# A change to a kernel

A Trainium2 kernel in raw Bass. Each change is traced through the code before it is run; then its result is given, and at the end why.

## The inputs

From the reference program:

~~~python
D_MODEL = 1024
BATCH = 1
SEQ = 256
DEPTH = 2
N_META = 16
ATT_BLOCK = 128
ATT_HEADS = 16
ATT_HEAD_DIM = 64
DN_HEADS = 8
DN_HEAD_DIM = 128
DN_CONV = 4
DN_CHUNK = 64
FFN_DIM = 2816
FFN_CONV = 3
N_ATTN_LAYERS = (DEPTH + 1) // 2
N_DN_LAYERS = DEPTH // 2
ATT_HD = ATT_HEADS * ATT_HEAD_DIM
DN_HD = DN_HEADS * DN_HEAD_DIM
ATT_IN = 4 * ATT_HD + ATT_HEADS
DN_IN = 4 * DN_HD + 2 * DN_HEADS
EPS = 1e-6
NEG = -1e30
N_A = DEPTH // 2
N_B = DEPTH - N_A
H_A = 16
NOPE_A = 64
ROPE_A = 32
V_A = 64
Q_LORA = 768
KV_LORA = 256
WIDTH_A = H_A * V_A
QBLOCK = 128
H_B = 16
HD_B = 64
WIDTH_B = H_B * HD_B
MOBA_BLOCK = 256
MOBA_TOPK = 3
QCHUNK = 8
THETA = 10000.0
LN_EPS = 1e-5
RMS_EPS = 1e-6
ALPHA = (2 * DEPTH) ** 0.25
BETA = (8 * DEPTH) ** (-0.25)
_drawn_inputs = setup_inputs
def setup_inputs(seed=0):
    out = dict(first_inputs(seed))
    for name, value in second_inputs(seed + 1).items():
        if name != "x":
            out[name + "_2"] = value
    return out
def setup_inputs(seed=0):
    import zlib
    import numpy as np
    out = dict(_drawn_inputs(seed))
    spreads = {}
    factors = {'mla_q_norm_2': 8.0, 'mla_kv_norm_2': 8.0}
    for name, (base, spread) in spreads.items():
        noise = np.random.default_rng([zlib.crc32(name.encode()), seed]).standard_normal(out[name].shape)
        drawn = base * np.exp(spread * noise) if base else spread * noise
        out[name] = __import__('jax').numpy.asarray(drawn.astype(out[name].dtype))
    for name, factor in factors.items():
        out[name] = (out[name] * factor).astype(out[name].dtype)
    return out
~~~

## The kernel

This version passes the check below. Parts that the changes do not touch are left out, as marked.

~~~python
from contextlib import ExitStack
import numpy as np
import concourse.bass as bass
from concourse import mybir
F32 = mybir.dt.float32
F32R = mybir.dt.float32r
ALU = mybir.AluOpType
ACT = mybir.ActivationFunctionType
AX = mybir.AxisListType.X
P = 128
D = 1024
KT = D // P
# ... lines 13 to 17 left out
FT = FFN // P
# ... lines 19 to 22 left out
TP = C * NC
# ... lines 24 to 114 left out
CHUNKS = {"attn": [8 * P] * 4, "out": [8 * P] * 4, "up": [8 * P] * 4, "down": [6 * P, 6 * P, 5 * P, 5 * P],
          "mla": [QL * P, QL * P, 2 * KVL * P, 8 * P], "s16": [2 * 16 + 112] * 4, "s64": [2 * 64 + 64] * 4,
          "s128": [2 * P] * 4}
STREAM = [("w_forget", "s16", 1), ("w_attn", "attn", PAIRS), ("w_attn_out", "out", 2), ("w_up0", "up", FT // 2),
          ("w_down0", "down", KT), ("w_beta_a", "s64", 1), ("w_dn", "attn", DNH), ("w_dn_out", "out", 2),
          ("w_up1", "up", FT // 2), ("w_down1", "down", KT), ("w_latent", "out", 2), ("w_k_rope", "s128", 1),
          ("w_mla", "mla", PAIRS), ("w_mla_out", "out", 2), ("w_moba", "attn", PAIRS), ("w_moba_out", "out", 2)]
KIND = {name: kind for name, kind, _ in STREAM}
# ... lines 123 to 134 left out
        before = self.base + self.n
# ... lines 136 to 140 left out
def wait(eng, sem, value):
    if not isinstance(value, int) or value > 0:
        eng.wait_ge(sem, value)
def build(nc, x, table, params, w, out):
# ... lines 145 to 151 left out
    with ctx:
# ... lines 153 to 156 left out
        banks = ctx.enter_context(nc.psum_tensor("banks", [P, 8, 512], F32))
        bank = [banks[:, i, :] for i in range(8)]
# ... lines 159 to 204 left out
        hi_done, lo_done, chunk_used = sem("hi_done"), sem("lo_done"), sem("chunk_used")
# ... lines 206 to 209 left out
        h_ready, m_ready = sem("h_ready"), sem("m_ready")
# ... lines 211 to 302 left out
        out_names = [n for n, kind, _ in STREAM if kind in ("out", "down")]
# ... lines 304 to 306 left out
        def chunk_width(name, q):
            return CHUNKS[KIND[name]][q]
        def split_hi(act, name, u, q):
            n, wd = chunk(name, u, q), chunk_width(name, q)
            act.wait_ge(loaded[q], u * 16 + 16 * (unit0[name] + 1))
            if unit0[name] or not isinstance(u, int) or u:
                act.wait_ge(chunk_used, n - 3)
            nc.scalar.activation(w_hi[:, q, 0:wd], raw[:, q, 0:wd], ACT.Copy).then_inc(hi_done, 1)
        def split_lo(dve, name, u, q):
# ... lines 316 to 319 left out
        def following(name, u):
            if isinstance(u, int) and u == UNITS[name] - 1:
# ... lines 322 to 325 left out
        def product(dst, q, w0, src, k, cols, first, last, m_cols=P):
            c0, c1 = cols
            hi, lo = w_hi[:, q, w0:w0 + m_cols], w_lo[:, q, w0:w0 + m_cols]
            nc.tensor.matmul(dst, hi, src[0][:, k, c0:c1], start=first, stop=False)
            nc.tensor.matmul(dst, hi, src[1][:, k, c0:c1], start=False, stop=False)
            return nc.tensor.matmul(dst, lo, src[0][:, k, c0:c1], start=False, stop=last)
        @block.sync
        def _(sp):
# ... lines 334 to 338 left out
            for name, kind, n in STREAM:
                def load(u):
                    w0 = 0
                    for q in range(4):
                        wd = chunk_width(name, q)
                        if unit0[name] or not isinstance(u, int) or u:
# ... lines 345 to 350 left out
                if name == "w_dn_out":
# ... lines 352 to 413 left out
        def rms_root(act, name, count, cols, dst, where=7, e="rms_row"):
            act.wait_ge(sq_used, sq0[name] + dict(REDUCE)[name])
            n_t = width(cols)
            nc.scalar.activation(dst[:, 0:n_t], bank[where][:, 0:n_t], ACT.Sqrt,
                                 bias=eps[e], scale=float(ROW * ROW) / count).then_inc(root_done, 1)
        def invert_root(dve, name, cols, src, dst):
            dve.wait_ge(root_done, root_no[name])
            nc.vector.reciprocal(dst[:, 0:width(cols)], src[:, 0:width(cols)]).then_inc(inverse_done, 1)
# ... lines 422 to 440 left out
        def x_split_act(act, src, cols, base, ready):
            for j in range(KT):
                act.wait_ge(ready[0], ready[1] + j + 1)
                nc.scalar.activation(x_hi[:, j, cols[0]:cols[1]], src[:, j, cols[0]:cols[1]], ACT.Copy).then_inc(xh_ready, 1)
# ... lines 445 to 471 left out
        def out_part(pe, wname, norm, src, cols, first_wait, mean, j, ks):
            c0, c1 = cols
            if ks[0] == 0:
                if j >= 4:
                    pe.wait_ge(z_ready if mean else sq_ready, (ZB[wname] if mean else sq0[norm]) + j - 3)
                weights_here(pe, wname, j // 4, j % 4)
# ... lines 478 to 483 left out
        def out_add(pe, wname, norm, cols, mean, j):
# ... lines 485 to 488 left out
            pe.wait_ge(z_ready, ZB[wname] + j + 1)
# ... lines 490 to 492 left out
        def tail_pe(pe, f, wname, norm, cols, mean):
# ... lines 494 to 496 left out
            def part(j, k0, k1):
                out_part(pe, wname, norm, o_op, cols, o_wait, mean, j, range(k0, k1))
            def add(j):
                out_add(pe, wname, norm, cols, mean, j)
# ... lines 501 to 513 left out
            for j in range(3):
                part(j, last, KT)
            part(3, 4, KT)
            add(0)
            part(4, 0, KT)
            add(1)
            add(2)
            part(5, 0, KT)
            add(3)
            add(4)
            part(6, 0, KT)
            add(5)
            part(7, 0, KT)
            add(6)
            add(7)
        def out_pe(pe, wname, norm, src, src_tiles, cols, first_wait, mean=False):
            down = src_tiles == FT
            c0, c1 = cols
            def tile(j, jr):
                if not down:
                    out_part(pe, wname, norm, src, cols, first_wait, mean, j, range(KT))
                    return
                if jr >= 2 or not isinstance(j, int):
                    pe.wait_ge(z_ready if mean else sq_ready, (ZB[wname] if mean else sq0[norm]) + j - 1)
                k = 0
                for q in range(4):
                    weights_here(pe, wname, j, q)
                    for t_ in range(chunk_width(wname, q) // P):
                        if isinstance(j, int) and j == 0:
                            first_wait(pe, k)
                        mm = product(bank[4 + jr % 2][:, c0:c1], q, t_ * P, src, k, cols, k == 0, k == src_tiles - 1)
                        k += 1
                    mm.then_inc(chunk_used, 1)
            def add(j, static=None):
                if mean:
                    pe.wait_ge(z_ready, ZB[wname] + j + 1)
                    mm = nc.tensor.matmul(bank[7][:, c0:c1], ones, m[:, j, c0:c1], start=j == 0, stop=j == KT - 1)
                    if j == KT - 1:
                        mm.then_inc(sum_done, 1)
                else:
                    sum_tile(pe, norm, j, KT, cols, static_j=static)
            if down:
                tile(0, 0)
                tile(1, 1)
                add(0)
                with pe.Fori(1, KT // 2) as i:
                    for r in range(2):
                        tile(i * 2 + r, r)
                        add(i * 2 + (r - 1), static=(r - 1) % 2)
                add(KT - 1)
            else:
                for j in range(KT):
                    tile(j, j)
                    if j:
                        add(j - 1)
                add(KT - 1)
        ZB = {"w_mla_out": 0, "w_moba_out": 8}
        def out_tile_done(wname, j):
            if KIND[wname] == "down":
                return chunk(wname, j, 3) + 1
            return chunk(wname, j // 4, j % 4) + 1 if isinstance(j, int) else chunk(wname, 0, 0) + j + 1
        def out_splits(eng, split, wname):
            def step(j):
                if KIND[wname] == "down":
                    f_ = following(wname, j)
                    for q in range(4):
                        split(eng, *f_, q)
                elif isinstance(j, int):
                    f_ = following(wname, j // 4)
                    if f_:
                        split(eng, *f_, j % 4)
            return step
        def out_act(act, wname, norm, cols):
            c0, c1 = cols
            split = out_splits(act, split_hi, wname)
            def tile(j, r):
                dst = bank[4 + r if "down" in wname else j % 4]
                if KIND[wname] == "down":
                    split(j)
                refill_first = KIND[wname] != "down" and j < 4
# ... lines 594 to 604 stand in the diff
            if KIND[wname] == "down":
                with act.Fori(1, KT // 2 - 1) as i:
                    for r in range(2):
                        tile(i * 2 + r, r)
                tile(KT - 2, 0)
                prime(act, norm)
                tile(KT - 1, 1)
            else:
                for j in range(2, KT):
                    if j == KT - 1:
# ... lines 615 to 620 stand in the diff
                with dve.Fori(0, KT - 1) as j:
# ... lines 622 to 628 stand in the diff
            c0, c1 = META, T
            for j in range(KT):
                dve.wait_ge(chunk_used, out_tile_done(wname, j))
                nc.vector.scalar_tensor_tensor(m[:, j, c0:c1], h[:, j, c0:c1], ALPHA, bank[j % 4][:, c0:c1],
                                               ALU.mult, ALU.add).then_inc(z_ready, 1)
                split(j)
            dve.wait_ge(sum_done, n_ln)
            st(nc.vector.tensor_scalar(root2[:, c0:c1], bank[7][:, c0:c1], 1.0 / D, None, ALU.mult))
            st.settle()
            dve.wait_ge(z_ready, ZB[wname] + KT)
            for j in range(KT):
                nc.vector.tensor_tensor(m[:, j, c0:c1], m[:, j, c0:c1], root2[:, c0:c1],
                                        ALU.subtract).then_inc(m_ready, 1)
            invert_root(dve, f"var{n_ln}", (c0, c1), root, rstd)
            dve.wait_ge(m_ready, MB_LN[n_ln] + KT)
            g0 = (n_ln - 1) * KT
            for j in range(KT + 2):
                if j < KT:
                    nc.vector.scalar_tensor_tensor(grouped(m[:, j, c0:c1]), grouped(m[:, j, c0:c1]),
                                                   pr("ln_g")[:, g0 + j:g0 + j + 1], spread_of((c0, c1)),
                                                   ALU.mult, ALU.mult).then_inc(ln_scaled, 1)
                if j >= 2 and n_ln == 1:
                    dve.wait_ge(h_ready, 4 * KT + j - 1)
                    x_split_dve(dve, h, (c0, c1), X_BASE["ln1"], j - 2)
        MB_LN = {1: 4 * KT, 2: 5 * KT}
        def ln_act(act, wname, n_ln):
            c0, c1 = META, T
            split = out_splits(act, split_hi, wname)
            for j in range(KT):
                split(j)
            prime(act, f"var{n_ln}")
            for j in range(KT):
                act.wait_ge(m_ready, MB_LN[n_ln] + j + 1)
                square(act, m[:, j, c0:c1], f"var{n_ln}", j, (c0, c1))
            rms_root(act, f"var{n_ln}", D, (c0, c1), root, where=3, e="ln_row")
            g0 = (n_ln - 1) * KT
            for j in range(KT):
                act.wait_ge(ln_scaled, g0 + j + 1)
                bias = pr("ln_b")[:, g0 + j:g0 + j + 1]
                nc.scalar.activation(h[:, j, c0:c1], m[:, j, c0:c1], ACT.Identity, bias=bias).then_inc(h_ready, 1)
                if n_ln == 1:
                    nc.scalar.activation(x_hi[:, j, c0:c1], m[:, j, c0:c1], ACT.Identity, bias=bias).then_inc(xh_ready, 1)
        SCALE = {0: 0.125, 1: 96 ** -0.5, 2: 0.125}
        def blocks(f):
            return BLK_A if f == 0 else BLK_B
        def span(f):
            return (0, T) if f == 0 else (META, T)
        def s_cols(f):
            at, res = 0, []
            for q0, q1 in blocks(f):
                n = q1 - blocks(f)[0][0]
                res.append((at, at + n))
                at += n
            return res
        def name_of(f):
            return ("w_attn", "w_mla", "w_moba")[f]
        def projected(f, p, which):
            q = {"q": (0, 1, 0), "k": (1, 2, 1), "v": (2, 2, 2), "g": (3, 3, 3)}[which][f]
            return chunk(name_of(f), p, q) + 1
        def pe_project(pe, f, p, aw):
            name = name_of(f)
            g = p + 8 * f
            cols = c0, c1 = span(f)
            src = {s: (q, 0, x_op, 0, KT) for q, s in enumerate("qkvg")}
            if f == 1:
                src = {"q": (0, 0, lat_op, 0, QL), "q1": (1, 0, lat_op, 0, QL), "k": (2, 0, lat_op, QL, KVL),
                       "v": (2, KVL * P, lat_op, QL, KVL), "g": (3, 0, x_op, 0, KT)}
            def feature(s, dst, width=P, part=None):
                q, w0, op, t0, n = src[s]
                weights_here(pe, name, p, q)
                for k in part or range(n):
                    if s == "q" and isinstance(p, int) and p == 0:
                        aw(pe, k)
                    mm = product(dst, q, w0 + k * width, op, t0 + k, cols, k == 0, k == n - 1)
                return mm
            def queries():
                wait(pe, q_ready, g)
                feature("q", bank[0][:, 0:c1 - c0]).then_inc(chunk_used, 1)
            def keys():
                if f == 1:
                    feature("q1", bank[0][:, 256:512]).then_inc(chunk_used, 1)
                wait(pe, k_ready, g)
                if f == 1 and isinstance(p, int) and p == 0:
# ... lines 712 to 729 left out
            def values():
# ... lines 731 to 736 left out
                for b, (b0, b1) in enumerate(blocks(f)):
                    dst = bank[2][:, b * P:(b + 1) * P]
                    for k in range(n):
                        hi, lo = (t_[:, t0 + k, b0:b0 + P] for t_ in op)
                        wk = slice(w0 + k * P, w0 + (k + 1) * P)
                        nc.tensor.matmul(dst, hi, w_hi[:, q, wk], start=k == 0, stop=False)
                        nc.tensor.matmul(dst, hi, w_lo[:, q, wk], start=False, stop=False)
                        mm = nc.tensor.matmul(dst, lo, w_hi[:, q, wk], start=False, stop=k == n - 1)
                mm.then_inc(chunk_used, 1)
            def gates(part=range(KT)):
                if 0 in part:
                    wait(pe, gate_ready, g)
                    if f < 2 and isinstance(p, int) and p == 0:
# ... lines 750 to 761 left out
        def pe_scores(pe, f, p):
# ... lines 763 to 776 left out
            for b, ((q0, q1), (s0, s1)) in enumerate(part):
                for hh in range(2):
                    dst, n = bank[5 - hh][:, s0:s1], s1 - s0
                    r = slice(64 * hh, 64 * hh + 64)
                    if f == 1:
                        mm = nc.tensor.matmul(dst, q_h[:, hh * SEQ + q0 - c0:hh * SEQ + q1 - c0],
                                              (k_n, k_1)[hh][:, 0:n], start=True, stop=True)
                    else:
                        mm = nc.tensor.matmul(dst, q_n[r, q0 - c0:q0 - c0 + P], k_n[r, 0:n], start=f == 2, stop=f == 2 or b == len(part) - 1)
                    if b == len(part) - 1:
                        mm.then_inc(s_done, 1)
        def pe_transposes(pe, f, p):
            g = p + 8 * f
            sc = s_cols(f)
            for hh in range(2):
                pe.wait_ge(p_ready, 2 * g + hh + 1)
                dst = (bank[6], bank[4])[hh]
# ... lines 794 to 797 left out
                for b, k0, k1, at in lay:
                    mm = nc.tensor.transpose(dst[0:P, at:at + P], p_e[0:P, hh, sc[b][0] + k0:sc[b][0] + k1], ident)
                if f == 0:
# ... lines 801 to 803 left out
                    mm = nc.tensor.transpose(dst[0:META, 384:384 + META], p_e[0:META, hh, 0:META], ident[0:META, 0:META])
# ... lines 805 to 820 left out
        def attention_pe(pe, f):
# ... lines 822 to 824 left out
            def step(p):
                first = isinstance(p, int) and p == 0
# ... lines 827 to 856 left out
        def small_pe(pe, name, dst, width):
            for q in range(4):
                weights_here(pe, name, 0, q)
                for t_ in range(2):
# ... lines 861 to 863 left out
                    mm = product(dst, q, t_ * width, x_op, k, (META, T) if name == "w_k_rope" else (0, T),
                                 k == 0, k == KT - 1)
                mm.then_inc(chunk_used, 1)
        def small_splits(eng, split, name):
            f_ = following(name, 0)
            for q in range(4):
                split(eng, *f_, q)
        def attention_act(act, st, f):
            c0, c1 = span(f)
            n = c1 - c0
            def copy_q(p):
# ... lines 875 to 878 left out
                if f == 0:
                    st(nc.scalar.activation(q_raw[:, 0:n], bank[0][:, 0:n], ACT.Copy))
                    nc.scalar.activation(q_sq[:, 0:n], bank[0][:, 0:n], ACT.Square).then_inc(q_copied, 1)
                else:
                    nc.scalar.activation(q_raw[:, 0:n], bank[0][:, 0:n], ACT.Copy).then_inc(q_copied, 1)
            def copy_k(p):
                if f == 1:
                    if not (isinstance(p, int) and p == 0):
                        act.wait_ge(s_done, 2 * (p + 8))
                    act.wait_ge(chunk_used, projected(f, p, "k"))
                    nc.scalar.activation(k_n[0:64, 0:n], bank[1][0:64, 0:n], ACT.Copy)
                    nc.scalar.activation(k_1[64:P, 0:n], bank[1][64:P, 0:n], ACT.Copy).then_inc(k_ready, 1)
                    return
                act.wait_ge(chunk_used, projected(f, p, "k"))
                if f == 0:
                    st(nc.scalar.activation(k_raw[:, 0:n], bank[1][:, 0:n], ACT.Copy))
                    nc.scalar.activation(k_sq[:, 0:n], bank[1][:, 0:n], ACT.Square).then_inc(k_copied, 1)
                else:
                    nc.scalar.activation(k_raw[:, 0:n], bank[1][:, 0:n], ACT.Copy).then_inc(k_copied, 1)
# ... lines 898 to 919 left out
            def pt_copies(p):
                g = p + 8 * f
                for hh in range(2):
                    act.wait_ge(pt_done, 2 * g + hh + 1)
                    src = (bank[6], bank[4])[hh]
                    if f == 0:
                        nc.scalar.activation(pt0[:, hh, 0:META], src[0:META, 384:384 + META], ACT.Copy)
                        if hh:
                            nc.scalar.activation(pt0[:, :, META:T], bank[7][0:META, :].rearrange("p (h t) -> p h t", h=2),
                                                 ACT.Copy)
                    nc.scalar.activation(pt[:, hh, :], src[:, 0:384], ACT.Copy).then_inc(pt_taken, 1)
            def value_rows(p):
                if f != 1:
                    act.wait_ge(chunk_used, projected(f, p, "v"))
                    nc.scalar.activation(v_f[:, 0:n], bank[2][:, 0:n], ACT.Copy).then_inc(vf_ready, 1)
            def value_copy(p):
# ... lines 936 to 940 left out
                if not (isinstance(p, int) and p == 0):
                    act.wait_ge(o_done, g)
                if f == 0:
                    nc.scalar.activation(v_s[0:META, 0, :], bank[2][0:META, 0:P], ACT.Copy)
                    nc.scalar.activation(v_s[:, 1:3, :], bank[2][:, P:3 * P], ACT.Copy).then_inc(v_ready, 1)
                else:
                    nc.scalar.activation(v_s[:, 0:2, :], bank[2][:, 0:2 * P], ACT.Copy).then_inc(v_ready, 1)
# ... lines 948 to 986 left out
        def attention_dve(dve, st, f):
# ... lines 988 to 991 left out
            def maxima(p):
                g = p + 8 * f
                if f == 0 and isinstance(p, int) and p == 0:
# ... lines 995 to 1012 left out
            def norm(p, which):
                g = p + 8 * f
                raw, t_, dst, side, ready, bk = {
                    "q": (q_raw, q_sq, q_n, q_side, q_ready, 0), "k": (k_raw, k_sq, k_n, k_side, k_ready, 1)}[which]
                if f == 1:
                    if which == "q":
                        dve.wait_ge(chunk_used, projected(f, p, "q"))
                        if isinstance(p, int) and p == 0:
# ... lines 1021 to 1028 left out
                if f == 0:
# ... lines 1030 to 1033 left out
                    nc.vector.scalar_tensor_tensor(dst[:, 0:n], raw[:, 0:n], gain, t_sin[:, 0:n], ALU.mult,
# ... lines 1035 to 1040 left out
                st(nc.vector.tensor_tensor(dst[rr, 0:n], raw[rr, 0:n], cos, ALU.mult))
                st.settle()
                nc.vector.tensor_tensor(dst[rr, 0:n], dst[rr, 0:n], t_sin[rr, 0:n], ALU.add).then_inc(ready, 1)
# ... lines 1044 to 1092 left out
            def splits(p, qs):
                for q in qs:
                    split_lo(dve, *following(name_of(f), p), q)
# ... lines 1096 to 1142 left out
        def two_products(pe, name, dsts, cols, x_base):
            for k in range(KT):
                pe.wait_ge(x_ready, x_base + k + 1)
                for q, dst in enumerate(dsts):
                    if k == 0:
                        weights_here(pe, name, 0, q)
                    mm = product(dst, q, k * P, x_op, k, cols, k == 0, k == KT - 1)
                    if k == KT - 1:
                        mm.then_inc(chunk_used, 1)
        def ffn_pe(pe, f):
            cols = c0, c1 = ffn_span(f)
            name = f"w_up{f}"
            def unit(u, sides=(0, 1)):
                for r in sides:
                    g = u * 2 + (r + FT * f)
                    if not (isinstance(u, int) and u == 0 and f == 0):
# ... lines 1159 to 1177 left out
        def ffn_act(act, st, f):
            c0, c1 = ffn_span(f)
            o0 = 0 if f == 0 else META
            def taps(u, r):
                g = u * 2 + (r + FT * f)
                for half, y in ((0, g_y), (1, u_y)):
                    act.wait_ge(chunk_used, chunk(f"w_up{f}", u, 2 * r + half) + 1)
                    if half == 0 and not (isinstance(u, int) and u == 0 and f == 0):
                        act.wait_ge(prod_ready, g - 1)
                    nc.scalar.activation(y[:, r, o0:T], bank[2 * r + half][:, o0:T], ACT.Copy,
                                         scale=conv_w(f, u * 2 + r, half, 2)).then_inc(tap_ready, 1)
            def rest(u, r):
# ... lines 1190 to 1195 left out
                nc.scalar.activation(hid_op[0][:, u * 2 + r, o0:T], hid[:, r, o0:T], ACT.Copy).then_inc(hid_hi_ready, 1)
# ... lines 1197 to 1205 left out
        def ffn_dve(dve, st, f):
            o0 = 0 if f == 0 else META
            def step(u, r):
# ... lines 1209 to 1222 left out
                split_lo(dve, *following(f"w_up{f}", u), 2 * r)
                split_lo(dve, *following(f"w_up{f}", u), 2 * r + 1)
# ... lines 1225 to 1234 left out
        def ffn_pool(pool, f):
            o0 = 0 if f == 0 else META
            def unit(u):
                for r in range(2):
                    g = u * 2 + (r + FT * f)
                    pool.wait_ge(gelu_done, g + 1)
                    if not (isinstance(u, int) and u == 0 and f == 0):
# ... lines 1242 to 1254 left out
        def dn_pe(pe):
            def feature(d, which):
                weights_here(pe, "w_dn", d, which)
                dst = bank[3] if which == 3 else dn_bank(d, which)
                for k in range(KT):
                    mm = product(dst[:, 0:T], which, k * P, x_op, k, (0, T), k == 0, k == KT - 1)
# ... lines 1261 to 1503 left out
            for k in range(KT - 2):
                pe.wait_ge(dn["olo"], k + 1)
                for j in range(4):
                    out_part(pe, "w_dn_out", "post2", o_op, TAIL, None, False, j, [k])
            pe.wait_ge(dn["olo"], KT)
            for j in range(4):
                out_part(pe, "w_dn_out", "post2", o_op, TAIL, None, False, j, [KT - 2, KT - 1])
            def add(j):
                out_add(pe, "w_dn_out", "post2", TAIL, False, j)
            add(0)
            out_part(pe, "w_dn_out", "post2", o_op, TAIL, None, False, 4, range(KT))
            add(1)
            add(2)
            out_part(pe, "w_dn_out", "post2", o_op, TAIL, None, False, 5, range(KT))
            add(3)
            add(4)
            out_part(pe, "w_dn_out", "post2", o_op, TAIL, None, False, 6, range(KT))
            add(5)
            out_part(pe, "w_dn_out", "post2", o_op, TAIL, None, False, 7, range(KT))
# ... lines 1523 to 1527 left out
        def dn_act(act, st):
# ... lines 1529 to 1532 left out
            nc.scalar.activation(bg[0:8, PAD:TP], bank[3][0:8, 0:T], ACT.Copy).then_inc(dn["raw"], 1)
            def tap(d, which, dst):
                act.wait_ge(chunk_used, chunk("w_dn", d, which) + 1)
                nc.scalar.activation(dst[:, d, PAD:TP], dn_bank(d, which)[:, 0:T], ACT.Copy,
# ... lines 1537 to 1543 left out
            def project(d):
# ... lines 1545 to 1553 left out
                if last:
# ... lines 1555 to 1561 left out
                    nc.scalar.activation(o_gate[:, d, :], bank[3][:, 0:T], ACT.Copy).then_inc(dn["gate"], 1)
# ... lines 1563 to 1575 left out
            def gate_columns():
                act.wait_ge(dn["bgt"], 1)
                nc.scalar.activation(bg_t[:], bank[3][0:C, 0:NC * 64], ACT.Copy).then_inc(dn["bgt_out"], 1)
# ... lines 1579 to 1597 left out
            def fixed_operands():
                for c in range(NC):
                    st(nc.scalar.activation(later_r[:, c * C:(c + 1) * C], tb("later"), ACT.Copy))
                st.settle()
                nc.scalar.activation(ident_r[:], tb("ident_c"), ACT.Copy).then_inc(dn["fixed"], 1)
                nc.scalar.activation(gc_neg_r[:], tb("sum_gc")[:, 0:C], ACT.Copy, scale=-1.0).then_inc(dn["fixed"], 1)
                nc.scalar.activation(bg[0:8, PAD:TP], bg[0:8, PAD:TP], ACT.Sigmoid).then_inc(dn["bg"], 1)
            def value_copy(h):
                act.wait_ge(dn["vt"], h + 1)
                nc.scalar.activation(vb_all[:, h, :, :], bank[6 + h % 2][0:C, 0:NC * P], ACT.Copy).then_inc(dn["vt_out"], 1)
            def decays(h):
# ... lines 1609 to 1617 left out
                st(nc.scalar.activation(g_last[:, h, :], e_row[:, h % 2, :].rearrange("p (c t) -> p c t", c=NC)[:, :, C - 1],
                                        ACT.Copy))
            def key_copies(h):
                act.wait_ge(dn["kt"], h + 1)
                act.wait_ge(dn["dec"], h + 1)
                for c in range(NC):
                    nc.scalar.activation(kd_all[:, h, c, :], bank[2][0:C, c * P:(c + 1) * P], ACT.Copy,
# ... lines 1625 to 1638 left out
            nc.scalar.activation(low, bank[3][0:C, 0:NB], ACT.Copy).then_inc(dn["low"], 1)
            last_silus()
            for n in range((LEVELS - 1) * DNH):
                act.wait_ge(dn["t"], n + 1)
                src, dst = by_chunk(bank[4 + n % 2][0:C, 0:TP]), by_chunk((d_in if n >= DNH else d_tr)[:, n % DNH, :])
                if n >= DNH:
                    src, dst = lower(src, n // DNH), lower(dst, n // DNH)
                nc.scalar.activation(dst, src, ACT.Copy).then_inc(dn["d_in"], 1)
                if turn_at(n + 3) is not None:
                    value_copy(turn_at(n + 3))
            for q in (2, 3):
                split_hi(act, "w_dn_out", 0, q)
            for c in range(NC):
                for hd in range(DNH + (1 if c < NC - 1 else 2)):
                    if hd < DNH:
# ... lines 1654 to 1658 left out
                        nc.scalar.activation(u_st[:, hd % 2, :], bank[2 + hd % 2][0:C, 0:P], ACT.Copy,
                                             scale=bg_t[:, c, hd:hd + 1]).then_inc(dn["u_out"], 1)
                    if 1 <= hd <= DNH:
                        g = c * DNH + hd - 1
                        act.wait_ge(dn["o"], g + 1)
                        nc.scalar.activation(o_raw[:, hd - 1, c * C:(c + 1) * C], bank[4 + (hd - 1) % 2][:, 0:C],
                                             ACT.Copy).then_inc(dn["o_out"], 1)
# ... lines 1666 to 1673 left out
            for hd in range(DNH):
                act.wait_ge(dn["onorm"], hd + 1)
                nc.scalar.activation(o_hi[:, hd, TAIL[0]:T], o_gate[:, hd, TAIL[0]:T], ACT.Copy).then_inc(dn["ohi"], 1)
            out_act(act, "w_dn_out", "post2", TAIL)
        def dn_dve(dve, st):
            bb = slice(32, 40)
            small_splits(dve, split_lo, "w_beta_a")
# ... lines 1681 to 1693 left out
            def project(d):
# ... lines 1695 to 1697 left out
                split_lo(dve, *after, 0)
                conv(d, 1, kn_all)
                split_lo(dve, *after, 1)
# ... lines 1701 to 1703 left out
                if not last:
                    split_lo(dve, *after, 2)
                    split_lo(dve, *after, 3)
# ... lines 1707 to 1827 left out
            for c in range(NC):
# ... lines 1829 to 1848 left out
                for hd in range(DNH + (2 if c < NC - 1 else 4)):
# ... lines 1850 to 1853 left out
                    if c == 0 and hd in SPLIT_AT:
                        split_lo(dve, "w_dn_out", 0, 2 + SPLIT_AT.index(hd))
# ... lines 1856 to 1872 left out
            out_dve(dve, "w_dn_out")
# ... lines 1874 to 1898 left out
        def dn_pool(pool):
            pool.wait_ge(chunk_used, chunk("w_dn", DNH - 1, 3) + 1)
            nc.gpsimd.tensor_copy(by_block(inv_b), tb("own_place").unsqueeze(1).to_broadcast([C, DNH * NC, BASE])).then_inc(dn["unit"], 1)
            for n in range(DNH):
# ... lines 1903 to 1905 left out
                split = "p (c b t) -> p c b t"
                blocks_of = tb("own_block").unsqueeze(1).unsqueeze(3).to_broadcast([C, NC, C // BASE, BASE])
                nc.gpsimd.tensor_tensor(x_st[:, n % 4, :].rearrange(split, c=NC, t=BASE), a_tr[:, n, :].rearrange(split, c=NC, t=BASE),
# ... lines 1909 to 1940 left out
        def latent_act(act, st):
            c0, c1 = META, T
            x_split_act(act, h, (c0, c1), X_BASE["post3"], (h_ready, 3 * KT))
            split = out_splits(act, split_hi, "w_latent")
            def tile(j):
                act.wait_ge(chunk_used, out_tile_done("w_latent", j))
                nc.scalar.activation(m[:, j, c0:c1], bank[j % 2][:, c0:c1], ACT.Copy).then_inc(z_lat, 1)
                name, jj = ("lat_q", j) if j < QL else ("lat_kv", j - QL)
                square(act, bank[j % 2][:, c0:c1], name, jj, (c0, c1))
                split(j)
            def high(j):
                act.wait_ge(lat_t, j + 1)
                nc.scalar.activation(lat_op[0][:, j, c0:c1], m[:, j, c0:c1], ACT.Copy).then_inc(lat_hi_ready, 1)
# ... lines 1954 to 1963 left out
            nc.scalar.activation(kr_raw[:], bank[3][:, c0:c1], ACT.Copy).then_inc(kr_seen, 1)
# ... lines 1965 to 1967 left out
        def latent_dve(dve, st):
            c0, c1 = META, T
            split = out_splits(dve, split_lo, "w_latent")
# ... lines 1971 to 1978 left out
            for j in range(QL + 1):
                split(j)
# ... lines 1981 to 1984 left out
            split(KT - 1)
# ... lines 1986 to 1991 left out
            small_splits(dve, split_lo, "w_k_rope")
# ... lines 1993 to 2006 left out
        def _(pe):
# ... lines 2008 to 2013 left out
            tail_pe(pe, 0, "w_attn_out", "post0", FULL, False)
# ... lines 2015 to 2020 left out
            keep_clock(8)
            ffn_pe(pe, 0)
            keep_clock(8)
            spread_pe(pe, "post1")
            keep_clock(18)
            sums_pe(pe, "pre2", KT, FULL)
            keep_clock(8)
            spread_pe(pe, "pre2")
            keep_clock(8)
            pe.wait_ge(tables_in, 16)
            dn_pe(pe)
            keep_clock(8)
            spread_pe(pe, "post2")
            keep_clock(18)
            sums_pe(pe, "pre3", KT, TAIL)
            keep_clock(8)
            spread_pe(pe, "pre3")
            keep_clock(8)
            ffn_pe(pe, 1)
            keep_clock(8)
            spread_pe(pe, "post3")
            keep_clock(24)
            latent_pe(pe)
            attention_pe(pe, 1)
            tail_pe(pe, 1, "w_mla_out", None, LAST, True)
            keep_clock(14)
            sums_pe(pe, "var1", KT, LAST)
            keep_clock(8)
            spread_pe(pe, "var1")
            keep_clock(8)
            attention_pe(pe, 2)
            tail_pe(pe, 2, "w_moba_out", None, LAST, True)
            sums_pe(pe, "var2", KT, LAST)
            spread_pe(pe, "var2")
        @block.scalar
        def _(act):
            st = Steps(act, act_step)
            def constants_and_first_weight():
                act.wait_ge(s_in, 32)
                nc.scalar.activation(ones_r, ones, ACT.Copy).then_inc(ones_ready, 1)
                nc.scalar.activation(sum_gc_r, tb("sum_gc"), ACT.Copy).then_inc(ones_ready, 1)
                prime(act, "pre0")
                for q in range(4):
                    split_hi(act, "w_forget", 0, q)
            pre_norm_act(act, "pre0", FULL, None, constants_and_first_weight)
            small_splits(act, split_hi, "w_forget")
            act.wait_ge(chunk_used, chunk("w_forget", 0, 3) + 1)
            nc.scalar.activation(sp_c[0:16], bank[3][0:16, 0:T], ACT.Identity, bias=pr("b_forget")[0:16]).then_inc(z_known, 1)
            act.wait_ge(z_known, 1)
            st(nc.scalar.activation(sp_a[0:16], sp_c[0:16], ACT.Abs))
            st.settle()
            st(nc.scalar.activation(sp_b[0:16], sp_a[0:16], ACT.Exp, scale=-1.0))
            st.settle()
            nc.scalar.activation(sp_a[0:16], sp_b[0:16], ACT.Ln, bias=ones[0:16, 0:1]).then_inc(ln_done, 1)
            attention_act(act, st, 0)
            out_act(act, "w_attn_out", "post0", FULL)
            pre_norm_act(act, "pre1", FULL, 0)
            ffn_act(act, st, 0)
            pre_norm_act(act, "pre2", FULL, 8)
            dn_act(act, st)
            pre_norm_act(act, "pre3", TAIL, 16)
            ffn_act(act, st, 1)
            latent_act(act, st)
            attention_act(act, st, 1)
            ln_act(act, "w_mla_out", 1)
            attention_act(act, st, 2)
            ln_act(act, "w_moba_out", 2)
        @block.vector
        def _(dve):
            st = Steps(dve, dve_step)
            st(nc.vector.memset(one_row[:], 1.0))
            st(nc.vector.memset(rs[:], 1.0))
            st(nc.vector.memset(mx[:], 0.0))
            st.settle()
            dve.wait_ge(s_in, 32)
            for q in range(4):
                split_lo(dve, "w_forget", 0, q)
            pre_norm_dve(dve, st, "pre0", gains["pre0"], FULL)
            small_splits(dve, split_lo, "w_forget")
            attention_dve(dve, st, 0)
# ... lines 2101 to 2106 stand in the diff
            dve.wait_ge(m_ready, 2 * KT)
            post_norm_dve(dve, st, "post1", gains["post1"], FULL)
            dve.wait_ge(h_ready, 16)
            pre_norm_dve(dve, st, "pre2", gains["pre2"], FULL)
# ... lines 2111 to 2116 stand in the diff
            dve.wait_ge(m_ready, 4 * KT)
            post_norm_dve(dve, st, "post3", gains["post3"], LAST)
            latent_dve(dve, st)
            st(nc.vector.memset(rs[:], 1.0))
            st(nc.vector.memset(mx[:], 0.0))
            st.settle()
            attention_dve(dve, st, 1)
            ln_dve(dve, st, "w_mla_out", 1)
            attention_dve(dve, st, 2)
            ln_dve(dve, st, "w_moba_out", 2)
        @block.gpsimd
        def _(pool):
            ffn_pool(pool, 0)
            pool.wait_ge(chunk_used, chunk("w_down0", KT - 1, 3) + 1)
            nc.gpsimd.memset(bg[:], 0.0)
            nc.gpsimd.memset(g_pad[:], 0.0)
            nc.gpsimd.memset(qd_all[:, :, 0:PAD], 0.0)
            nc.gpsimd.memset(kn_all[:, :, 0:PAD], 0.0)
            nc.gpsimd.memset(v_all[:, :, 0:PAD], 0.0).then_inc(dn["zero"], 1)
            pool.wait_ge(dn["bg"], 2)
            dn_pool(pool)
            ffn_pool(pool, 1)
def lay_out(inp):
    f32 = np.float32
    def cols(wm, c0, n):
        b = wm[:, c0:c0 + n]
        return b.reshape(b.shape[0] // P, P, n).transpose(1, 0, 2).reshape(P, -1)
    def units(lists):
        return np.ascontiguousarray(np.stack([np.concatenate(x, 1) for x in lists])).astype(f32, copy=False)
    def outs(wm):
        return units([[cols(wm, (4 * u + q) * P, P) for q in range(4)] for u in range(2)])
    w = {}
    wa = inp["attn_w_in"][0]
    w["w_attn"] = units([[cols(wa, s * D + p * P, P) for s in range(4)] for p in range(PAIRS)])
    w["w_attn_out"] = outs(inp["attn_w_out"][0])
    wd = inp["dn_w_in"][0]
    w["w_dn"] = units([[cols(wd, s * D + p * P, P) for s in range(4)] for p in range(DNH)])
    w["w_dn_out"] = outs(inp["dn_w_out"][0])
    for f in range(2):
        up, down = inp["ffn_w_up"][f], inp["ffn_w_down"][f]
        w[f"w_up{f}"] = units([[cols(up, half * FFN + (2 * u + r) * P, P) for r in range(2) for half in range(2)]
                               for u in range(FT // 2)])
        w[f"w_down{f}"] = units([[cols(down, j * P, P)] for j in range(KT)])
    wm = inp["mla_w_in_2"][0]
    w["w_latent"] = outs(wm[:, 0:D])
    uq, ukv = inp["mla_w_uq_2"][0], inp["mla_w_ukv_2"][0]
    def gather(wm_, parts):
        return cols(np.concatenate([wm_[:, c:c + n] for c, n in parts], 1), 0, sum(n for _, n in parts))
    w["w_mla"] = units([[
        gather(uq, [(2 * p * 96, 96), (2 * p * 96 + 80, 16), (2 * p * 96 + 64, 16)]),
        gather(uq, [((2 * p + 1) * 96 + 64, 32), ((2 * p + 1) * 96 + 80, 16), ((2 * p + 1) * 96 + 64, 16),
                    ((2 * p + 1) * 96, 64)]),
        gather(ukv, [((2 * p + i) * 128, 64) for i in range(2)]),
        gather(ukv, [((2 * p + i) * 128 + 64, 64) for i in range(2)]),
        cols(wm, D + 32 + p * P, P)] for p in range(PAIRS)])
    w["w_mla_out"] = outs(inp["mla_w_o_2"][0])
    kv, wi = inp["moba_w_kv_2"], inp["moba_w_in_2"][0]
    w["w_moba"] = units([[cols(wi, p * P, P), cols(kv, p * P, P), cols(kv, D + p * P, P), cols(wi, D + p * P, P)]
                         for p in range(PAIRS)])
    w["w_moba_out"] = outs(inp["moba_w_o_2"][0])
    where, width = param_columns()
    par = np.zeros((P, width), f32)
    def put(name, a, r0=0):
        at, n = where[name]
        a = a.reshape(a.shape[0], -1)
        assert a.shape[1] == n, (name, a.shape, n)
        par[r0:r0 + a.shape[0], at:at + n] = a
    for name, src in (("mix_pre", "norm_mix_pre"), ("mix_post", "norm_mix_post"), ("ffn_pre", "norm_ffn_pre"),
                      ("ffn_post", "norm_ffn_post"), ("ln_g", "ln_g_2"), ("ln_b", "ln_b_2")):
        put(name, inp[src].reshape(2, KT, P).transpose(2, 0, 1))
    put("q_gain", np.tile(inp["attn_q_norm"][0], 2)[:, None])
    put("k_gain", np.tile(inp["attn_k_norm"][0], 2)[:, None])
    put("b_forget", inp["attn_b_forget"][0][:, None])
    put("a_log", inp["dn_a_log"][0][:, None], 32)
    put("dt_bias", inp["dn_dt_bias"][0][:, None], 32)
    put("o_gain", inp["dn_o_norm"][0][:, None])
    put("q_lat", inp["mla_q_norm_2"][0].reshape(QL, P).T)
    put("kv_lat", inp["mla_kv_norm_2"][0].reshape(KVL, P).T)
    put("dn_conv", inp["dn_conv"][0].reshape(4, 3, DNH, P).transpose(3, 2, 1, 0))
    put("ffn_conv", inp["ffn_conv"].reshape(2, 3, 2, FT, P).transpose(4, 0, 3, 2, 1))
# ... lines 2197 to 2226 left out
~~~

## The check

Each version is built for the chip and then run in the instruction-level simulator with its race detector on. The run must end, and the outputs must be finite and agree with the reference within bounds. A version can fail by a data race, a semaphore race, a deadlock, NaN or inf, wrong values, a read of memory that it has not written, or a refusal by the build. The simulator fills memory that was never written with NaN and refuses most reads of bytes that still belong to an earlier tile.

## Change 1, to the kernel above

~~~diff
--- before.py
+++ after.py
@@ -594,11 +594,11 @@
                 if refill_first:
                     split(j)
                 act.wait_ge(chunk_used, out_tile_done(wname, j))
-                nc.scalar.activation(m[:, j, c0:c1], dst[:, c0:c1], ACT.Copy).then_inc(m_ready, 1)
                 n = j + sq0[norm]
                 wait(act, sq_used, n - 1)
                 nc.scalar.activation(sq[:, r, c0:c1], dst[:, c0:c1], ACT.Square).then_inc(sq_ready, 1)
-                if KIND[wname] != "down" and not refill_first:
+                nc.scalar.activation(m[:, j, c0:c1], dst[:, c0:c1], ACT.Copy).then_inc(m_ready, 1)
+                if KIND[wname] != "down" and not refill_first and j < KT - 1:
                     split(j)
             tile(0, 0)
             tile(1, 1)
@@ -615,6 +615,8 @@
                         prime(act, norm)
                     tile(j, j % 2)
             rms_root(act, norm, D, cols, root)
+            if KIND[wname] != "down":
+                split(KT - 1)
         def out_dve(dve, wname):
             split = out_splits(dve, split_lo, wname)
             if KIND[wname] == "down":
@@ -622,7 +624,7 @@
                     split(j)
                 split(KT - 1)
             else:
-                for j in range(KT):
+                for j in range(KT - 1):
                     split(j)
         def ln_dve(dve, st, wname, n_ln):
             split = out_splits(dve, split_lo, wname)
@@ -2101,6 +2103,7 @@
             out_dve(dve, "w_attn_out")
             dve.wait_ge(m_ready, KT)
             post_norm_dve(dve, st, "post0", gains["post0"], FULL)
+            out_splits(dve, split_lo, "w_attn_out")(KT - 1)
             dve.wait_ge(h_ready, 8)
             pre_norm_dve(dve, st, "pre1", gains["pre1"], FULL)
             ffn_dve(dve, st, 0)
@@ -2111,6 +2114,7 @@
             dn_dve(dve, st)
             dve.wait_ge(m_ready, 3 * KT)
             post_norm_dve(dve, st, "post2", gains["post2"], TAIL)
+            out_splits(dve, split_lo, "w_dn_out")(KT - 1)
             dve.wait_ge(h_ready, 24)
             pre_norm_dve(dve, st, "pre3", gains["pre3"], TAIL)
             ffn_dve(dve, st, 1)
~~~

### Trace

1. Hunks in order.
- `out_act.tile`: the Square into `sq[:, r]` (`sq_ready`) now precedes the Copy into `m` (`m_ready`). Both read `dst`, which is bank `j % 4` for "out" kinds and bank `4 + r` for "down". The split for j = 7 is dropped here.
- After `rms_root`: `split(KT - 1)` on ACT for "out" kinds (`w_hi`, `raw`, `hi_done`).
- `out_dve`: the loop runs j = 0..6.
- DVE blocks after "post0" and "post2": the j = 7 `split_lo` follows `post_norm_dve`.

2. Deferred splits: is the order of chunks kept? For j = 7, `following(wname, 1)` with q = 3 is the last chunk split in the phase before and after the change. On ACT, q = 0, 1, 2 come from j = 4, 5, 6, then `rms_root`, then q = 3. DVE runs 0..6, the post norm, then 7. Each engine still takes chunks in increasing order, so the counts of `hi_done` and `lo_done` keep their meaning.

3. Can the deferral close a cycle? `rms_root` waits `sq_used` for all eight tiles, which the PE supplies through `add(0)`..`add(7)` in `tail_pe`. Those need only the "out" weights of units 0 and 1, split by j = 0..3. The next unit's q = 3 is first needed by `ffn_pe`, after the sums and spreads. The post norm on DVE needs the root and the spread, and neither uses `w_lo`. ACT issues its q = 3 split right after `rms_root` on its own. No cycle shows in the printed lines.

4. New order in the tile: does the wait `sq_used, n - 1` now ahead of the Copy block anything? For tile 2 it needs about the first square's sum, `add(0)`. In `tail_pe`, `add(0)` follows `part(3, 4, KT)` and needs only tile 0's square. Tile 3 needs `add(1)`, issued after `part(4)`, which needs tile 0's square only. The m copies are waited on by DVE at `m_ready, KT`, after all tiles. So progress holds, and the operands of both activations are unchanged.

5. Who frees the bank? `out_part`, for j >= 4, has `pe.wait_ge(z_ready if mean else sq_ready, (ZB[wname] if mean else sq0[norm]) + j - 3)`. At j = 4 with `mean` False this is `sq_ready >= sq0 + 1`, met by the Square of tile 0. Previously the Copy of tile 0 stood ahead of that Square in the strict FIFO of ACT, so the increment covered both reads. Now the Copy `m[:, 0, c0:c1] <- bank[0]` is behind the increment.

6. Does some other wait at part 4 cover the Copy?
- `weights_here(pe, wname, 1, 0)` needs the hi and lo splits of unit 1, q = 0. For j = 0, `refill_first` is true, so `split(0)` is issued at the top of tile 0, before both activations. It proves nothing about the Copy. The lo split depends on that hi split and on `chunk_used`.
- The PE order is `add(0)`, then `part(4, 0, KT)`. `add(0)` consumes only square 0.
- `dn_pe` has the same sequence: `add(0)`, then `out_part(..., 4, range(KT))`.

Most lines inside `out_part` after the weights and inside `out_add` are left out; with `mean` False the printed waits name `sq_ready` alone. So the Copy of tile 0 reads bank 0 while the first matmul of part 4 may write it with `start`.

7. Other tiles. Part 5 comes after `add(2)`, whose square 2 is behind copies 0 and 1 on ACT, so bank 1 is safe. Part 6 follows `add(4)` and bank 2's copy is behind that too; part 7 follows `add(5)`, so copy 3 is covered.

8. "down" tiles: at j = 2 the wait is `sq0 + 1`, bank 4. The unit 2 weights come from `split(1)` at the top of tile 1, after the Copy of tile 0 in the ACT queue, and `hi_done` therefore covers it. A middle trip, j = 4, needs `split(3)` in tile 3, after copy 2. This path holds, which leaves only part 4 in the "out" kinds.

9. Weight of the finding: the Trainium skill's PSUM page says TensorE writing and ScalarE reading the same bank and quadrant must be guarded by semaphore, and that the hardware does not arbitrate. In time the Copy may well end before `add(0)` does, but no increment states that, and a race detector looks for the missing edge. It occurs first at `w_attn_out`, tile 4 against copy 0, and again at `w_dn_out`. The moved splits look sound. Forecast: an unordered PSUM read and write on bank 0, reported as a data race.

Verdict before the run: it fails with a data race (chance of passing: 6 in 100).

### Result

The version failed with a data race.

~~~text
PsumBankConflict: PSUM bank conflict (core 0): PE WRITE(banks) and the earlier Activation READ(banks) both use PSUM bank 0, partitions 0-31, and nothing orders them: the earlier instruction is Activation instruction #235 and engine PE is only synchronized with Activation instructions through #234.
Prior Instruction I-7507 : ACT Activation out=[dt.float32@m_set:[[2176, 128], [1, 272]]] in=[dt.float32@banks_set:[[4096, 128], [1, 272]], 0, 1, 0] func=ActivationFunctionType.Copy  update:S[m_ready]++1
Current Instruction I-1332 :  PE Matmult wait:S[lo_done]>=41 out=[dt.float32@banks_set:[[4096, 128], [1, 272]]] in=[dt.float32r@o_hi_51_set:[[2176, 128], [1, 272]], dt.float32r@w_hi_set:[[4096, 128], [1, 128]]] start_tensor_calc=True stop_tensor_calc=False tile_size=(128, 128) tile_position=(0, 0) 
~~~

## Trying a fix

Steps 5 and 6 found it: Activation #235 is the Copy I-7507 of tile 0, one past the Square #234 to which PE is synchronized. Matmult I-1332, waiting on lo_done 41, opens part 4 in bank 0. Part 4 needs a wait for that Copy's m_ready.

~~~diff
--- before.py
+++ after.py
@@ -475,4 +475,6 @@
                 if j >= 4:
                     pe.wait_ge(z_ready if mean else sq_ready, (ZB[wname] if mean else sq0[norm]) + j - 3)
+                    if wname in ("w_attn_out", "w_dn_out"):
+                        pe.wait_ge(m_ready, (0 if wname == "w_attn_out" else 2 * KT) + j - 3)
                 weights_here(pe, wname, j // 4, j % 4)
             for k in ks:
~~~

Tile j now waits for the Copy of tile j - 4 in both phases. The bases 0 and 2 * KT agree with the DVE waits for KT and 3 * KT. Copy 2 needs add(0) and Copy 3 needs add(1), both issued before the parts that wait for them, so no cycle arises. The risk lies in left-out code: keep_clock or a spread may write a last tile's bank after its Square but before its Copy. Chance of passing: 84 in 100.

The patched version passed the check.

The run confirms that waiting for `m_ready` closes the race while the Square stays first and the splits stay deferred; the patched version was not run on a chip. It cures the fault. "Part 4 needs a wait" is too narrow: restoring Copy before Square would serve too. The waits at tiles 5 to 7 repeat order that the adds before those parts and the ACT queue already gave, if each add waits for its tile's square as step 7 takes it; the lines of `out_add` that would show this are left out. `w_dn_out` is covered, though no run tested that branch alone.

## Why change 1 failed

A semaphore increment attached to an engine instruction, such as these activations, covers the compute reads that stand ahead of it on its engine, and none behind it. Before the change the Copy stood ahead of the Square, so the single count in `sq_ready` freed the bank of both reads.

A chip would be exposed too: the Trainium skill's PSUM page says a TensorE write and a ScalarE read of one bank and quadrant at once raise `PSUM_COLLISION` and can return wrong data. The actual overlap was not run.

The trace in hindsight. The forecast was right; steps 5 and 6 decided it and hold. Two slips elsewhere do not change the verdict. Step 3 says the weights of units 0 and 1 are split by j = 0..3, but `following(wname, 0)` is unit 1, so those four splits serve unit 1 alone; unit 0 was split before this phase (in `dn_act`, for example, by `split_hi(act, "w_dn_out", 0, q)`). Step 7 puts the copy of bank 2 "behind" `add(4)`; Copy 2 stands ahead of square 4 on ACT, and that is what makes bank 2 safe.

Steps 3 and 6 leaned partly on left-out lines: the body of `weights_here`, the rest of `out_part`, and `out_add`. The result settles the doubt in step 6, since no unseen wait covered the Copy, and the patched version passes with the moved splits that steps 2 and 3 accepted. The recurrence named at `w_dn_out` was not reached by the failing run; the patched version adds its wait there as well. It passed, so the worry in the fix's forecast about `keep_clock` and the spreads did not come true.

To carry over. When two reads of a PSUM bank on one engine are swapped, check which of them carries the semaphore that the bank's next writer waits for; that increment must stand on or behind the last read, unless another wait of the writer covers it.
